# RWKV-7 chunk recurrence: PSUM banks of the triangular-inverse products and the tensor engine's wait for the carried state

A Trainium2 kernel in raw Bass, reviewed for correctness before it was run.

## The reference

~~~python
import jax, jax.numpy as jnp
from jax import lax
import numpy as np
D_MODEL = 1024
BATCH = 1
SEQ = 1024
DEPTH = 2
N_META = 16
A_HEADS = 8
HEAD_DIM = 64
A_WIDTH = A_HEADS * HEAD_DIM
KV_RANK = 256
IDX_HEADS = 4
IDX_DIM = 64
TOPK_MAX = 256
Q_BLOCK = 128
ROPE_THETA = 500000.0
ROT_DIM = HEAD_DIM // 4
B_HEADS = 8
B_HEAD_DIM = 64
B_WIDTH = B_HEADS * B_HEAD_DIM
DECAY_LORA = 64
AAA_LORA = 64
MV_LORA = 32
GATE_LORA = 160
GN_EPS = 64e-5
FFN_HIDDEN = 4 * D_MODEL
NORM_EPS = 1e-6
A_COLS = A_WIDTH + KV_RANK + IDX_HEADS * IDX_DIM + IDX_DIM + IDX_HEADS
B_COLS = 3 * B_WIDTH + DECAY_LORA + AAA_LORA + GATE_LORA
IN_COLS = A_COLS + B_COLS
kernel_name = "hymba_dsa_rwkv7_hybrid_trunk"
def _rmsnorm(x, g):
    x32 = x.astype(jnp.float32)
    y = x32 * lax.rsqrt(jnp.mean(x32 * x32, axis=-1, keepdims=True) + NORM_EPS) * g.astype(jnp.float32)
    return y.astype(x.dtype)
def _layernorm(x, g, b):
    x32 = x.astype(jnp.float32)
    mu = jnp.mean(x32, axis=-1, keepdims=True)
    var = jnp.mean(jnp.square(x32 - mu), axis=-1, keepdims=True)
    return (x32 - mu) * lax.rsqrt(var + NORM_EPS) * g + b
def _split(z, sizes):
    return jnp.split(z, np.cumsum(sizes)[:-1].tolist(), axis=-1)
def _partial_rope(t, cos, sin):
    shp = (t.shape[1],) + (1,) * (t.ndim - 3) + (ROT_DIM // 2,)
    c = cos.reshape(shp)
    s = sin.reshape(shp)
    t1 = t[..., : ROT_DIM // 2]
    t2 = t[..., ROT_DIM // 2: ROT_DIM]
    return jnp.concatenate([t1 * c - t2 * s, t2 * c + t1 * s, t[..., ROT_DIM:]], axis=-1)
def _dsa_attention(q, k, v, qi, ki, wi, topk):
    Bn, T, H, Dh = q.shape
    nblk = -(-T // Q_BLOCK)
    pad = nblk * Q_BLOCK - T
    padT = lambda a: jnp.pad(a, [(0, 0), (0, pad)] + [(0, 0)] * (a.ndim - 2))
    qp, qip, wip = padT(q), padT(qi), padT(wi)
    key_pos = jnp.arange(T)
    bidx = jnp.arange(Bn)[:, None, None]
    scale = Dh ** -0.5
    neg = jnp.finfo(jnp.float32).min
    def block(i):
        start = i * Q_BLOCK
        qb = lax.dynamic_slice_in_dim(qp, start, Q_BLOCK, axis=1)
        qib = lax.dynamic_slice_in_dim(qip, start, Q_BLOCK, axis=1)
        wib = lax.dynamic_slice_in_dim(wip, start, Q_BLOCK, axis=1)
        qpos = start + jnp.arange(Q_BLOCK)
        causal = key_pos[None, :] <= qpos[:, None]
        logits = jnp.einsum('bqhd,bsd->bqhs', qib, ki)
        score = jnp.einsum('bqh,bqhs->bqs', wib, jax.nn.relu(logits))
        score = jnp.where(causal[None], score, -jnp.inf)
        _, idx = lax.top_k(score, topk)
        valid = idx <= qpos[None, :, None]
        ks = k[bidx, idx]
        vs = v[bidx, idx]
        s = jnp.einsum('bqhd,bqkd->bqhk', qb, ks) * scale
        s = jnp.where(valid[:, :, None, :], s, neg)
        p = jax.nn.softmax(s, axis=-1)
        return jnp.einsum('bqhk,bqkd->bqhd', p, vs)
    out = lax.map(block, jnp.arange(nblk))
    return jnp.moveaxis(out, 0, 1).reshape(Bn, nblk * Q_BLOCK, H, Dh)[:, :T]
def _rwkv7_scan(r, decay, k, v, kk, b):
    Bn, T, H, N = r.shape
    xs = tuple(jnp.moveaxis(t, 1, 0) for t in (r, decay, k, v, kk, b))
    def step(S, inp):
        r_t, w_t, k_t, v_t, kk_t, b_t = inp
        sa = jnp.einsum('bhij,bhj->bhi', S, kk_t)
        S = S * w_t[:, :, None, :] - sa[..., None] * b_t[:, :, None, :] + v_t[..., None] * k_t[:, :, None, :]
        y = jnp.einsum('bhij,bhj->bhi', S, r_t)
        return S, y
    S0 = jnp.zeros((Bn, H, N, N), jnp.float32)
    _, y = lax.scan(step, S0, xs)
    return jnp.moveaxis(y, 0, 1)
def _mixer(u, w_in_l, mu_l, kv_norm, w_uk, w_uv, idx_g, idx_b, w0, w2, a0, a2, g2,
           k_k, k_a, r_k, ln_w, ln_b, w_o, v_first, vmix, cos, sin, topk):
    Bn, T, _ = u.shape
    z = (u @ w_in_l).astype(jnp.float32)
    zA, zB = z[..., :A_COLS], z[..., A_COLS:]
    q, ckv, qi, ki, wi = _split(zA, [A_WIDTH, KV_RANK, IDX_HEADS * IDX_DIM, IDX_DIM, IDX_HEADS])
    q = _partial_rope(q.reshape(Bn, T, A_HEADS, HEAD_DIM), cos, sin)
    c = _rmsnorm(ckv, kv_norm)
    k_att = _partial_rope(c @ w_uk, cos, sin)
    v_att = c @ w_uv
    qi = _partial_rope(qi.reshape(Bn, T, IDX_HEADS, IDX_DIM), cos, sin)
    ki = _partial_rope(_layernorm(ki, idx_g, idx_b), cos, sin)
    wi = wi * (IDX_HEADS ** -0.5 * IDX_DIM ** -0.5)
    attn = _dsa_attention(q, k_att, v_att, qi, ki, wi, topk).reshape(Bn, T, A_WIDTH)
    zB_prev = jnp.pad(zB, ((0, 0), (1, 0), (0, 0)))[:, :T]
    zB = zB + (zB_prev - zB) * mu_l
    sizes = [B_WIDTH] * 3 + [DECAY_LORA, AAA_LORA, GATE_LORA] + ([MV_LORA] if vmix is not None else [])
    parts = _split(zB, sizes)
    r, k, v, xw, xa, xg = parts[:6]
    w = -jax.nn.softplus(-(w0 + jnp.tanh(xw) @ w2)) - 0.5
    decay = jnp.exp(-jnp.exp(w))
    a = jax.nn.sigmoid(a0 + xa @ a2)
    g = jax.nn.sigmoid(xg) @ g2
    if vmix is None:
        v_first = v
    else:
        v0, v2 = vmix
        v = v + (v_first - v) * jax.nn.sigmoid(v0 + parts[6] @ v2)
    hd = lambda t: t.reshape(Bn, T, B_HEADS, B_HEAD_DIM)
    kk = hd(k * k_k)
    kk = kk / jnp.maximum(jnp.linalg.norm(kk, axis=-1, keepdims=True), 1e-12)
    k = k * (1.0 + (a - 1.0) * k_a)
    rh, kh, vh = hd(r), hd(k), hd(v)
    y = _rwkv7_scan(rh, hd(decay), kh, vh, kk, kk * hd(a))
    mean = jnp.mean(y, axis=-1, keepdims=True)
    var = jnp.mean(jnp.square(y - mean), axis=-1, keepdims=True)
    y = ((y - mean) * lax.rsqrt(var + GN_EPS)).reshape(Bn, T, B_WIDTH) * ln_w + ln_b
    bonus = jnp.sum(rh * kh * r_k.reshape(B_HEADS, B_HEAD_DIM), axis=-1, keepdims=True) * vh
    y = (y + bonus.reshape(Bn, T, B_WIDTH)) * g
    out = jnp.concatenate([attn, y], axis=-1) @ w_o
    return out.astype(u.dtype), v_first
def setup_inputs(seed: int = 0) -> dict:
    key = jax.random.key(seed)
    ks = iter(jax.random.split(key, 40))
    nrm = lambda shape, scale: jax.random.normal(next(ks), shape, jnp.float32) * scale
    uni = lambda shape, lo, hi: jax.random.uniform(next(ks), shape, jnp.float32, lo, hi)
    gain = lambda shape: 1.0 + nrm(shape, 0.02)
    L1 = DEPTH - 1
    return {
        "x": nrm((BATCH, SEQ, D_MODEL), 1.0),
        "meta_tokens": nrm((N_META, D_MODEL), 1.0),
        "norm_mix_pre": gain((DEPTH, D_MODEL)),
        "norm_mix_post": gain((DEPTH, D_MODEL)),
        "norm_ffn_pre": gain((DEPTH, D_MODEL)),
        "norm_ffn_post": gain((DEPTH, D_MODEL)),
        "w_in": nrm((DEPTH, D_MODEL, IN_COLS), D_MODEL ** -0.5),
        "mu_shift": uni((DEPTH, B_COLS), 0.0, 1.0),
        "kv_norm": gain((DEPTH, KV_RANK)),
        "w_uk": nrm((DEPTH, KV_RANK, HEAD_DIM), KV_RANK ** -0.5),
        "w_uv": nrm((DEPTH, KV_RANK, HEAD_DIM), KV_RANK ** -0.5),
        "idx_k_norm_g": gain((DEPTH, IDX_DIM)),
        "idx_k_norm_b": nrm((DEPTH, IDX_DIM), 0.02),
        "time_w0": uni((DEPTH, B_WIDTH), -6.0, -1.0),
        "time_w2": nrm((DEPTH, DECAY_LORA, B_WIDTH), 0.5 * DECAY_LORA ** -0.5),
        "time_a0": nrm((DEPTH, B_WIDTH), 0.1),
        "time_a2": nrm((DEPTH, AAA_LORA, B_WIDTH), AAA_LORA ** -0.5),
        "time_g2": nrm((DEPTH, GATE_LORA, B_WIDTH), GATE_LORA ** -0.5),
        "time_k_k": 0.85 + nrm((DEPTH, B_WIDTH), 0.02),
        "time_k_a": 1.0 + nrm((DEPTH, B_WIDTH), 0.02),
        "time_r_k": nrm((DEPTH, B_WIDTH), 0.1),
        "ln_x_w": gain((DEPTH, B_WIDTH)),
        "ln_x_b": nrm((DEPTH, B_WIDTH), 0.02),
        "w_in_vmix": nrm((L1, D_MODEL, MV_LORA), D_MODEL ** -0.5),
        "mu_vmix": uni((L1, MV_LORA), 0.0, 1.0),
        "time_v0": nrm((L1, B_WIDTH), 0.1),
        "time_v2": nrm((L1, MV_LORA, B_WIDTH), MV_LORA ** -0.5),
        "w_o": nrm((DEPTH, A_WIDTH + B_WIDTH, D_MODEL), (A_WIDTH + B_WIDTH) ** -0.5),
        "w_up": nrm((DEPTH, D_MODEL, FFN_HIDDEN), D_MODEL ** -0.5),
        "w_down": nrm((DEPTH, FFN_HIDDEN, D_MODEL), FFN_HIDDEN ** -0.5),
    }
def reference(x, meta_tokens, norm_mix_pre, norm_mix_post, norm_ffn_pre, norm_ffn_post,
              w_in, mu_shift, kv_norm, w_uk, w_uv, idx_k_norm_g, idx_k_norm_b,
              time_w0, time_w2, time_a0, time_a2, time_g2, time_k_k, time_k_a, time_r_k,
              ln_x_w, ln_x_b, w_in_vmix, mu_vmix, time_v0, time_v2, w_o, w_up, w_down):
    f32 = jnp.float32
    Bn = x.shape[0]
    topk = min(TOPK_MAX, x.shape[1] // 4)
    meta = jnp.broadcast_to(meta_tokens[None].astype(x.dtype), (Bn, N_META, D_MODEL))
    h = jnp.concatenate([meta, x], axis=1)
    T = h.shape[1]
    pos = jnp.arange(T, dtype=f32)
    inv_freq = ROPE_THETA ** (-jnp.arange(0, ROT_DIM, 2, dtype=f32) / ROT_DIM)
    ang = pos[:, None] * inv_freq[None, :]
    cos, sin = jnp.cos(ang), jnp.sin(ang)
    v_first = None
    for l in range(DEPTH):
        if l == 0:
            w_in_l, mu_l, vmix = w_in[0], mu_shift[0], None
        else:
            w_in_l = jnp.concatenate([w_in[l], w_in_vmix[l - 1]], axis=1)
            mu_l = jnp.concatenate([mu_shift[l], mu_vmix[l - 1]], axis=0)
            vmix = (time_v0[l - 1], time_v2[l - 1])
        u = _rmsnorm(h, norm_mix_pre[l])
        mix, v_first = _mixer(u, w_in_l, mu_l, kv_norm[l], w_uk[l], w_uv[l],
                              idx_k_norm_g[l], idx_k_norm_b[l], time_w0[l], time_w2[l],
                              time_a0[l], time_a2[l], time_g2[l], time_k_k[l], time_k_a[l],
                              time_r_k[l], ln_x_w[l], ln_x_b[l], w_o[l], v_first, vmix,
                              cos, sin, topk)
        h = h + _rmsnorm(mix, norm_mix_post[l]).astype(h.dtype)
        u = _rmsnorm(h, norm_ffn_pre[l])
        f = jnp.square(jax.nn.relu(u @ w_up[l])) @ w_down[l]
        h = h + _rmsnorm(f, norm_ffn_post[l]).astype(h.dtype)
    return h[:, N_META:].astype(x.dtype)
_drawn_inputs = setup_inputs
def setup_inputs(seed=0):
    import zlib
    import numpy as np
    out = dict(_drawn_inputs(seed))
    spreads = {}
    factors = {'norm_ffn_pre': 2.698,
     'norm_ffn_post': 2.825,
     'kv_norm': 5.327,
     'idx_k_norm_g': 2.927,
     'idx_k_norm_b': 3.537,
     'time_v0': 129.557,
     'time_w2': 3.72,
     'time_a0': 2.777,
     'time_k_k': 3.756,
     'time_k_a': 3.585,
     'ln_x_w': 4.196,
     'ln_x_b': 4.359,
     'w_in_vmix': 3.946,
     'mu_vmix': 7.574,
     'time_v2': 3.987}
    for name, (base, spread) in spreads.items():
        noise = np.random.default_rng([zlib.crc32(name.encode()), seed]).standard_normal(out[name].shape)
        drawn = base * np.exp(spread * noise) if base else spread * noise
        out[name] = __import__('jax').numpy.asarray(drawn.astype(out[name].dtype))
    for name, factor in factors.items():
        out[name] = (out[name] * factor).astype(out[name].dtype)
    return out
~~~

## The kernel before

This version passed the check below.

Parts that the change does not touch are left out, as marked.

~~~python
from contextlib import ExitStack, contextmanager
import numpy as np
import concourse.bass as bass
from concourse import mybir
F32 = mybir.dt.float32
I32 = mybir.dt.int32
U8 = mybir.dt.uint8
ALU = mybir.AluOpType
ACT = mybir.ActivationFunctionType
P = 128
D = 1024
KT = D // P
SEQ, META = 1024, 16
T = SEQ + META
DEPTH = 2
SLICES, SW = 3, 348
W = SLICES * SW
CH = 64
NCH = -(-T // CH)
ZW = NCH * CH
HEAD = 64
TOPK = 256
KV = 256
FFN = 4 * D
MT_FFN = FFN // P
QB = 128
NQB = -(-T // QB)
FIRST_SEL = TOPK // QB
NSEL = NQB - FIRST_SEL
RING = 4
NEG = -1.0e30
MASKED = -3.0e38
NORM_EPS, GN_EPS = 1e-6, 64e-5
DECAY = float(np.exp(-0.5))
LEVELS = 6
Z_MISC, Z_KI, Z_QI, Z_C, Z_Q, Z_R, Z_K, Z_V, Z_LORA, Z_XG = 0, 1, 2, 4, 6, 10, 14, 18, 22, 23
NZ = 24
ORDER = [Z_KI, Z_QI, Z_QI + 1, Z_MISC, Z_C, Z_C + 1, *range(Z_Q, Z_R), Z_LORA, Z_XG, *range(Z_K, Z_LORA), *range(Z_R, Z_K)]
K_UNIT = 12
PLAIN = (Z_KI, Z_QI, Z_QI + 1, Z_C, Z_C + 1, *range(Z_Q, Z_Q + 4))
BITS = 31
BITS_AFTER = {8: 1, "val": 3, 9: 2, 10: 2, 11: 3, 12: 2, 13: 3, 14: 2, 15: 3, 16: 2, 17: 3, 18: 2, 19: 3}
assert sum(BITS_AFTER.values()) == BITS
SIGNED = (7, 8)
UNITS = NZ + KT + MT_FFN + KT * (FFN // D)
PARAMS = dict(mix_pre=8, mix_post=8, ffn_pre=8, ffn_post=8, mu=NZ, kvn=2, ig=1, ib=1,
              w0=4, a0=4, kk=4, ka=4, rk=4, lnw=4, lnb=4, v0=4)
PCOL, NP_ = {}, 0
# ... lines 49 to 51 left out
CONSTS = dict(ident=P, ones=P, blockmean=P, center=P, causal=P, ident2=CH, strict=CH, inv0=CH, inv0t=CH,
              levels=(LEVELS - 1) * CH, incl=CH, nincl=CH, reset=ZW, shifts=31, eps=2)
CCOL, NC_ = {}, 0
# ... lines 55 to 57 left out
AUX = dict(w2a2=512, g2a=512, g2b=512, uk=2 * P, uv=2 * HEAD, cos=W, sin=W)
ACOL, NA_ = {}, 0
# ... lines 60 to 62 left out
ITEMS = ("u0", "u1", "center", "u2", "kivar", "u3", "u4", "u5", "u6", "csq", "u7", "u8", "key", "val",
         *(f"u{n}" for n in range(9, 19)), "kk", *(f"u{n}" for n in range(19, NZ)))
ROPES = {"qi0": 5, "qi1": 6, "ki": 7, "q0": 10, "q1": 11, "q2": 12, "q3": 13, "key": 14}
ROPE = {name: j for j, name in enumerate(ROPES)}
ON_DVE = 3
TRI = {name: n % 2 for n, name in enumerate(ITEMS)}
TRI_USES = [sum(t == side for t in TRI.values()) for side in range(2)]
TRI_USE = {name: sum(TRI[m] == TRI[name] for m in ITEMS[:n]) for n, name in enumerate(ITEMS)}
VIRTUAL = [name for name in ITEMS if name[0] != "u"]
ARENA = KT * W + MT_FFN * W
U0, Z0 = 0, KT * W
SC0 = Z0 + NZ * ZW
SEL_W = [min(P * (b + 1), T) for b in range(NQB)]
SC_AT = [sum(SEL_W[FIRST_SEL:b]) for b in range(NQB)]
TAIL0 = SC0 + sum(SEL_W[FIRST_SEL:])
SPLIT, HALF = W // 2, W // 4
SQUARES = FFN // D
PRODUCTS = 7
PAIRS = 2 * SQUARES * KT // 2
# ... lines 82 to 95 left out
PAIR = P // 4
# ... lines 97 to 104 left out
PTW = 2 * (NQB - 1) * P
# ... lines 106 to 109 left out
def chunk_buffers():
    spaces = [[X_S0 + 4 * ZW, Z0], [Z0 + Z_KI * ZW, Z0 + (Z_KI + 1) * ZW],
              [Z0 + Z_LORA * ZW, Z0 + (Z_LORA + 1) * ZW], [X_KK0 + 4 * ZW, ARENA],
              [ARENA, ARENA + 2 * W]]
    sizes = dict(kr0=512, kr1=512, bh=256, kh=256, vh=256, vk=512, bm=256, abt=256, akt=256, m=256, mt=256,
                 x=256, off=256, u=256, s=256, ep0=4 * (CH + 1), ep1=4 * (CH + 1), en=256,
                 lb=256, lk=256)
# ... lines 117 to 122 left out
CB = chunk_buffers()
# ... lines 124 to 188 left out
def trunk(nc, h_in, units, small, params, consts, rope, heads, out):
    with ExitStack() as ctx:
        def sb(name, cols, dt=F32):
            return ctx.enter_context(nc.sbuf_tensor(name, [P, cols], dt))
# ... lines 193 to 204 left out
        ps = ctx.enter_context(nc.psum_tensor("ps", [P, 8, 512], F32))
        h_dram = nc.dram_tensor("h_scratch", (KT, P, W), F32, kind="Internal").ap()
        att_dram = nc.dram_tensor("att_scratch", (P, 4, W), F32, kind="Internal").ap()
        v_dram = nc.dram_tensor("vfirst_scratch", (4, P, T), F32, kind="Internal").ap()
        names = (
# ... lines 210 to 222 left out
            "rwkv_in", "scan_ready", "exp_ready", "bd_ready", "gram_ready", "gram_used", "turned_ready", "pairs_ready", "pairs_used", "km_out",
            "b_turned", "bm_out", "m_ready", "mt_ready", "x_ready", "x_out",
            "mx_ready", "w_ready", "w_out", "u_mm", "u_out", "s_ready", "s_out", "y_out", "rwkv_done",
            "mean_ready", "gn_sq", "bonus_in", "bonus_ready", "gate_ready", "gate_out", "spread_ready", "post_used")
        S = {n: ctx.enter_context(nc.semaphore(n)) for n in names}
        landed = [ctx.enter_context(nc.semaphore(f"unit_landed{k}")) for k in range(RING)]
        h_landed = [ctx.enter_context(nc.semaphore(f"h_landed{k}")) for k in range(KT)]
# ... lines 230 to 326 left out
        NSHIFT = shifted_before(NZ)
        NLOG = len(logits)
# ... lines 329 to 337 left out
        SCORES = maxima[-1]
# ... lines 339 to 395 left out
        def _(pool):
# ... lines 397 to 404 left out
            for l in range(DEPTH):
# ... lines 406 to 431 left out
                def weight_sums(l, q, j):
# ... lines 433 to 439 left out
                    for i, x, y, op in ((1, quarter(b, 0), quarter(b, 1), ALU.add),
                                        (2, w_sum(p, 1), quarter(a, 0), ALU.subtract),
                                        (3, quarter(a, 0), quarter(b, 0), ALU.subtract),
                                        (4, quarter(a, 1), w_sum(p, 2), ALU.subtract)):
                        nc.gpsimd.tensor_tensor(w_sum(p, i), x, y, op).then_inc(S["weights_ready"], 1)
                        pool.wait_ge(S["weights_ready"], w.next("weights_ready"))
# ... lines 446 to 500 left out
        def _(pe):
# ... lines 502 to 557 left out
                   z(Z_KI)[r:r + HEAD, k0:k0 + kn], start=True, stop=True).then_inc(S["logit_ready"], 1)
            def turn(l, name, lhs, src):
                b = tri_bank(name)
                if tri_out(l, name) > 1:
                    pe.wait_ge(tri(name), tri_out(l, name) - 1)
                for s in range(SLICES):
                    ins = mm(ps[:, b + s, 0:SW], lhs, src[:, slice_(s)], start=True, stop=True)
                ins.then_inc(S["virt_done"], 1)
            def pair_sums(l):
                b = tri_bank("kk")
                pe.wait_ge(tri("kk"), tri_out(l, "kk") - 1)
                pe.wait_ge(S["kk_sq"], 4 * (l + 1))
                for s in range(SLICES):
                    for g in range(4):
                        ins = mm(of_pair(ps, g)[:, b + s, 0:SW], pair_sum, z(Z_R + g)[:, slice_(s)], start=True, stop=True)
                ins.then_inc(S["virt_done"], 1)
            def out_of(l, name):
                pe.wait_ge(tri(name), tri_out(l, name))
            def seven(l, q, j):
                p = l * PAIRS + q * KT // 2 + j
                pos, a, b = pair_slots(q, j)
                raw, t = (U0, TU0) if q % 2 == 0 else (HID0, TH0)
                have = sums_of(l, 0 if q % 2 == 0 else 1 + q // 2)
                quarter = lambda k, right: ring[:, k * D + right * 4 * P:k * D + (right + 1) * 4 * P]
                upper, lower = (lambda k, side: side_of(raw, k, side)), (lambda k, side: side_of(raw, 4 + k, side))
                t_ = lambda i: (lambda k: t_at(t, i, k, k + 1)[:, 0])
                fresh = j == 0 and (q == 0 or q % 2 == 1)
                def product(i, lhs, rhs, sums=0, weights=0, ready=None):
                    n = PRODUCTS * p + i
                    if n >= 4:
                        pe.wait_ge(S["acc_free"], n - 3)
                    if fresh and sums:
                        pe.wait_ge(S["sums_ready"], have + sums)
                    if weights:
                        pe.wait_ge(S["weights_ready"], 4 * p + weights)
                    for k in range(KT // 2):
                        if ready:
                            pe.wait_ge(S["u_ready"], ready + k)
                        for s in range(2):
                            ins = mm(acc_at(n)[:, s], lhs[:, k * P:(k + 1) * P], rhs(k)[:, s * HALF:(s + 1) * HALF],
                                     start=(k == 0), stop=(k == KT // 2 - 1))
                    ins.then_inc(S["products"], 1)
                for k in (a, b):
                    pe.wait_ge(landed[k], 16 * ((l * UNITS + pos) // RING + 1))
                first = 2 * KT * l + KT + 1 if fresh and q == 0 else None
                product(0, quarter(a, 0), lambda k: upper(k, 0), sums=1 if q else 0, ready=first)
                product(1, quarter(a, 1), lambda k: lower(k, 0), sums=3 if q else 0, ready=first and first + 4)
                product(2, w_sum(p, 2), t_(2), sums=4, weights=2)
                product(3, w_sum(p, 3), lambda k: upper(k, 1), sums=5, weights=3)
                product(4, w_sum(p, 1), t_(1), weights=1)
                product(5, quarter(b, 1), t_(4), sums=6)
                product(6, w_sum(p, 4), lambda k: lower(k, 1), weights=4)
            ident2 = const("ident2")
            bh, kh, vh, m, mt, x, off, bm, akt, s_, u_, lb, lk = (
                cb4(n) for n in ("bh", "kh", "vh", "m", "mt", "x", "off", "bm", "akt", "s", "u", "lb", "lk"))
            vm, km = cb("vk", 512)[:, 0:256].rearrange("p (g n) -> p g n", g=4), \
                cb("vk", 512)[:, 256:512].rearrange("p (g n) -> p g n", g=4)
            half_bank = lambda b0, b1, g: ps[:, b1 if g > 1 else b0, (g % 2) * CH:(g % 2 + 1) * CH]
            quad = lambda b, g, c0=0, n=CH: ps[:, b, c0 + g * n:c0 + (g + 1) * n]
            def in_quarters(out, lhs, rhs, start=True, stop=True):
                for r in (0, HEAD):
                    ins = mm(out[r:r + HEAD], lhs[r:r + HEAD], rhs[r:r + HEAD], start=start, stop=stop)
                return ins
            def pe_gram(w, odd):
                kr = cb4("kr%d" % odd, P)
                pe.wait_ge(S["bd_ready"], w.next("bd_ready"))
                for g in range(4):
                    in_quarters(quad(6, g, n=P), bh[:, g], kr[:, g])
                    ins = in_quarters(quad(1, g), kr[:, g, 0:CH], bh[:, g])
                ins.then_inc(S["gram_ready"], 1)
            def pe_beside(w, n, odd):
                kr = cb4("kr%d" % odd, P)
                if n == 2:
                    pe.wait_ge(S["y_out"], w.next("y_out"))
                    for g in range(4):
                        ins = in_quarters(quad(3, g, n=P), kh[:, g], kr[:, g])
                    ins.then_inc(S["pairs_ready"], 1)
                if n == 3:
                    pe.wait_ge(S["gram_used"], w.next("gram_used"))
                    for g in range(4):
                        in_quarters(quad(6, g), vh[:, g], ident2)
                        ins = in_quarters(quad(6, g, 256), kh[:, g], ident2)
                    ins.then_inc(S["turned_ready"], 1)
                if n == 4:
                    pe.wait_ge(S["pairs_used"], w.next("pairs_used"))
                    for g in range(4):
                        ins = in_quarters(quad(3, g), bh[:, g], ident2)
                    ins.then_inc(S["b_turned"], 1)
                if n == 5:
                    pe.wait_ge(S["km_out"], w.next("km_out"))
                    for g in range(4):
                        in_quarters(quad(6, g), kr[:, g, 0:CH], s_[:, g], start=True, stop=False)
                        ins = in_quarters(quad(6, g), akt[:, g], vm[:, g], start=False, stop=True)
                    ins.then_inc(S["w_ready"], 1)
            def pe_chunk(w, odd, last=False):
                rt = cb4("kr%d" % odd, P)[:, :, CH:P]
                pairs = lambda half: (2 * half, 2 * half + 1)
                for n in range(1, LEVELS):
                    for half in range(2):
                        pe.wait_ge(S["m_ready"], w.next("m_ready"))
                        for g in pairs(half):
                            ins = in_quarters(half_bank(0, 1, g), off[:, g], m[:, g])
                        ins.then_inc(S["x_ready"], 1)
                    pe_beside(w, n, odd)
                    if n == 1:
                        pe.wait_ge(S["s_out"], w.next("s_out", 2))
                    for half in range(2):
                        pe.wait_ge(S["x_out"], w.next("x_out"))
                        pe.wait_ge(S["mt_ready"], w.next("mt_ready"))
                        if n < LEVELS - 1:
                            for g in pairs(half):
                                ins = in_quarters(half_bank(4, 7, g), mt[:, g], x[:, g])
                            ins.then_inc(S["mx_ready"], 1)
                        for g in pairs(half):
                            ins = in_quarters(half_bank(2, 5, g), x[:, g], mt[:, g])
                        ins.then_inc(S["mx_ready"], 1)
                pe.wait_ge(S["w_out"], w.next("w_out"))
                if not last:
                    pe_gram(w, 1 - odd)
                for half in range(2):
                    pe.wait_ge(S["mt_ready"], w.next("mt_ready"))
                    for g in pairs(half):
                        ins = in_quarters(half_bank(2, 5, g), mt[:, g], akt[:, g])
                    ins.then_inc(S["u_mm"], 1)
                pe.wait_ge(S["bm_out"], w.next("bm_out"))
                for half in range(2):
                    for g in pairs(half):
                        y = quad(3, g)
                        in_quarters(y, s_[:, g], rt[:, g], start=True, stop=False)
                        in_quarters(y, vm[:, g], lk[:, g], start=False, stop=False)
                        in_quarters(half_bank(4, 7, g), km[:, g], vm[:, g], start=True, stop=False)
                        if g % 2 == 0:
                            pe.wait_ge(S["u_out"], w.next("u_out"))
                        in_quarters(half_bank(4, 7, g), bm[:, g], u_[:, g], start=False, stop=True)
                        ins = in_quarters(y, u_[:, g], lb[:, g], start=False, stop=True)
                    ins.then_inc(S["s_ready"], 1)
            def pe_chunks(w):
                pe_gram(w, 0)
                for c in range(NCH):
                    pe_chunk(w, c % 2, last=c == NCH - 1)
            pe.wait_ge(S["consts_in"], 48)
            for l in range(DEPTH):
                base = l * UNITS
                norm_sums(KT, sq_at)
                unit(l, 0)
                unit(l, 1)
                out_of(l, "u0")
                turn(l, "center", const("center"), z(Z_KI))
                unit(l, 2)
                pe.wait_ge(S["ki_sq"], l + 1)
                turn(l, "kivar", const("blockmean"), ki_sq)
                pe.wait_ge(S["small_in"], 32 * (l + 1))
                unit(l, 3)
                unit(l, 4)
                pe.wait_ge(S["z_ready"], l * NSHIFT + 1)
                for b in range(NQB):
                    n = rows(b)
                    ins = nc.tensor.transpose(ps[0:n, 6, 4 * b:4 * b + 4], z(Z_MISC)[64:68, b * QB:b * QB + n],
                                              ident[64:68, 64:68])
                ins.then_inc(S["wi_ready"], 1)
                pe.wait_ge(S["idx_in"], w.next("idx_in"))
                unit(l, 5, range(0, 16))
                unit(l, 6, range(16, 32))
                pe.wait_ge(S["csq_ready"], l + 1)
                b = tri_bank("csq")
                pe.wait_ge(tri("csq"), tri_out(l, "csq") - 1)
                for k in range(2):
                    for s in range(SLICES):
                        ins = mm(ps[:, b + s, 0:SW], const("ones"), zsq[k][:, slice_(s)], start=(k == 0), stop=(k == 1))
                ins.then_inc(S["virt_done"], 1)
                unit(l, 7, range(32, 48))
                unit(l, 8, range(48, NLOG))
                pe.wait_ge(S["c_ready"], l + 1)
                b = tri_bank("key")
                pe.wait_ge(tri("key"), tri_out(l, "key") - 1)
                for s in range(SLICES):
                    for k in range(2):
                        ins = mm(ps[:, b + s, 0:SW], ax("uk", k * P, P), z(Z_C + k)[:, slice_(s)],
                                 start=(k == 0), stop=(k == 1))
                ins.then_inc(S["virt_done"], 1)
                c = tri_bank("val")
                pe.wait_ge(tri("val"), tri_out(l, "val") - 1)
                for b in range(NQB):
                    n = rows(b)
                    for k in range(2):
                        ins = mm(ps[0:n, c + b // 8, (b % 8) * HEAD:(b % 8 + 1) * HEAD],
                                 z(Z_C + k)[:, b * QB:b * QB + n], ax("uv", k * HEAD, HEAD),
                                 start=(k == 0), stop=(k == 1))
                ins.then_inc(S["virt_done"], 1)
                unit(l, 9)
                unit(l, 10)
                unit(l, 11)
                for n in range(12, NZ):
                    unit(l, n)
                    if n == 18:
                        pair_sums(l)
                out_of(l, f"u{NZ - 2}")
                out_of(l, f"u{NZ - 1}")
                pe.wait_ge(S["attn_in"], w.next("attn_in"))
                for u in range(len(jobs) + 2):
                    if u < len(jobs):
                        b, g = jobs[u]
# ... lines 760 to 898 left out
        def _(act):
# ... lines 900 to 967 left out
            def act_chunk(w, i, odd, first=False, last=False):
                for n in range(1, LEVELS):
# ... lines 970 to 973 left out
                    if n == 1:
                        if not first:
                            y_copy(w, i - 1)
                        act.wait_ge(S["s_out"], w.next("s_out", 2))
                        if not last:
                            act_factors(w, i + 1, 1 - odd)
# ... lines 980 to 991 left out
            for l in range(DEPTH):
# ... lines 993 to 1112 left out
                act_chunk(w, 0, 0, first=True)
                with w.loop((NCH - 3) // 2, s_out=4, turned_ready=2, b_turned=2, x_ready=4 * (LEVELS - 1), w_ready=2, u_mm=4,
                            s_ready=4) as i:
                    act_chunk(w, i * 2 + 1, 1)
# ... lines 1117 to 1140 left out
        def _(dve):
            v = nc.vector
            for name, n in (("sq_used", 2), ("s_out", 2)):
                nc.vector.sem_inc(S[name], n)
            w = Tally(dve, S, tile_out=2, s_out=2, y_out=1)
            def do(ins):
                ins.then_inc(S["dve_done"], 1)
# ... lines 1148 to 1184 left out
            def operand_sums(raw, t, i, k0, k1, last=True):
                b11, b12 = parts(raw, k0, k1, 0), parts(raw, k0, k1, 1)
                b21, b22 = parts(raw, 4 + k0, 4 + k1, 0), parts(raw, 4 + k0, 4 + k1, 1)
                if i == 1:
                    ins = v.tensor_tensor(t_at(t, 1, k0, k1), b12, b11, ALU.subtract)
                elif i == 2:
                    ins = v.tensor_tensor(t_at(t, 2, k0, k1), b22, t_at(t, 1, k0, k1), ALU.subtract)
                elif i == 3:
                    ins = v.tensor_tensor(b12, b22, b12, ALU.subtract)
                else:
                    ins = v.tensor_tensor(t_at(t, 4, k0, k1), b21, t_at(t, 2, k0, k1), ALU.subtract)
                do(ins)
                if last:
# ... lines 1198 to 1292 left out
                do(v.tensor_tensor(dst, hi, lo, ALU.bitwise_or))
            def last_step():
                do(v.tensor_scalar(acc_i, pos, 1.0, None, ALU.mult))
                plus(trial_i, acc_i)
                count_ge(selected)
                do(v.scalar_tensor_tensor(acc_i, count, float(TOPK), pos, ALU.is_ge, ALU.is_equal))
                plus(best_i, acc_i)
            def make_mask(b, step):
                j, n, x = b - FIRST_SEL, rows(b), sc(b)[0:rows(b)]
                eq, pre = z(Z_QI)[0:n, 0:SEL_W[b]], z(Z_QI + 1)[0:n, 0:SEL_W[b]]
                t, above, left = (a[0:n, j:j + 1] for a in (best, count, trial))
                if step == 0:
                    do(v.tensor_scalar(eq, x, t, None, ALU.is_equal))
                if step == 1:
                    do(v.tensor_scalar(x, x, t, None, ALU.is_gt, ALU.add, accum_out=above))
                if step == 2:
                    do(v.tensor_scalar(left, above, -1.0, float(TOPK), ALU.mult, ALU.add))
                if step == 3:
                    do(v.tensor_tensor_scan(pre, eq, eq, 0.0, ALU.add, ALU.max))
                if step == 4:
                    do(v.scalar_tensor_tensor(eq, pre, left, eq, ALU.is_le, ALU.mult))
                if step == 5:
                    do(v.tensor_tensor(x, x, eq, ALU.add))
                if step == 6:
                    do(v.tensor_scalar(x, x, -NEG, NEG, ALU.mult, ALU.add))
            def dve_operand(i, odd, name):
                at = bass.ds(i * CH, CH)
                ep, en, kr = cb4("ep%d" % odd, CH + 1), cb4("en", CH), cb4("kr%d" % odd, P)
                if name == "vh":
                    return v.tensor_copy(cb4("vh"), four(Z0 + Z_V * ZW, ZW)[:, :, at])
                dst, src, f = dict(kap=(kr[:, :, 0:CH], X_KK0, ep[:, :, 0:CH]), rt=(kr[:, :, CH:P], Z0 + Z_R * ZW, ep[:, :, 1:]),
                                   bh=(cb4("bh"), X_A0, en), kh=(cb4("kh"), Z0 + Z_K * ZW, en))[name]
                return v.tensor_tensor(dst, four(src, ZW)[:, :, at], f, ALU.mult)
            def over2(ap):
                return ap.unsqueeze(1).broadcast_to([P, 2, ap.shape[1]])
            def new_state(w, odd, half):
                s_ = cb4("s")[:, 2 * half:2 * half + 2]
                dve.wait_ge(S["s_ready"], w.next("s_ready"))
                do(v.tensor_tensor(s_, s_, bank4(7 if half else 4, CH)[:, 0:2], ALU.add))
                decay = cb4("ep%d" % odd, CH + 1)[:, 2 * half:2 * half + 2, CH:CH + 1].broadcast_to([P, 2, CH])
                v.tensor_tensor(s_, s_, decay, ALU.mult).then_inc(S["s_out"], 1)
                dve.wait_ge(S["s_out"], w.next("s_out"))
            def dve_chunk(w, i, odd, first=False, last=False):
                half2 = lambda name, half: cb4(name)[:, 2 * half:2 * half + 2]
                bank2 = lambda b0, b1, half: bank4(b1 if half else b0, CH)[:, 0:2]
                level = lambda n: over4(const("levels")[:, n * CH:(n + 1) * CH])
                ident2 = const("ident2")
                dve.wait_ge(S["gram_ready"], w.next("gram_ready"))
                v.tensor_tensor(cb4("abt"), bank4(6, P)[:, :, 0:CH], over4(const("strict")), ALU.mult)\
                    .then_inc(S["dve_done"], 1)
                abt_done = w.next("dve_done")
                for half in range(2):
                    m = half2("m", half)
                    v.tensor_tensor(m, bank4(1, CH)[:, 2 * half:2 * half + 2], over2(const("inv0")), ALU.mult)\
                        .then_inc(S["dve_done"], 1)
                    m_done = w.next("dve_done")
                    if half == 0:
                        dve.wait_ge(S["dve_done"], abt_done)
                        v.tensor_tensor(cb4("off"), cb4("abt"), level(0), ALU.mult)
                    dve.wait_ge(S["dve_done"], m_done)
                    v.tensor_tensor(m, m, over2(ident2), ALU.add).then_inc(S["m_ready"], 1)
                for half in range(2):
                    mt = half2("mt", half)
                    if not first:
                        dve.wait_ge(S["u_mm"], w.next("u_mm"))
                    do(v.tensor_tensor(mt, half2("abt", half), over2(const("inv0t")), ALU.mult))
                    v.tensor_tensor(mt, mt, over2(ident2), ALU.add).then_inc(S["mt_ready"], 1)
                if not first:
                    new_state(w, 1 - odd, 0)
                    new_state(w, 1 - odd, 1)
                for n in range(1, LEVELS):
                    dve.wait_ge(S["x_ready"], w.next("x_ready", 2))
                    if n < LEVELS - 1:
                        v.tensor_tensor(cb4("off"), cb4("abt"), level(n), ALU.mult)
                    if n == 2:
                        dve.wait_ge(S["pairs_ready"], w.next("pairs_ready"))
                        v.tensor_tensor(cb4("akt"), bank4(3, P)[:, :, 0:CH], over4(const("strict")), ALU.mult)
                    if n == 3 and not last:
                        dve.wait_ge(S["exp_ready"], w.next("exp_ready"))
                        dve_operand(i + 1, 1 - odd, "kap")
                    if n == 4 and not last:
                        dve.wait_ge(S["turned_ready"], w.next("turned_ready"))
                        dve_operand(i + 1, 1 - odd, "kh")
                    if n == 5 and not last:
                        dve.wait_ge(S["b_turned"], w.next("b_turned"))
                        dve_operand(i + 1, 1 - odd, "bh").then_inc(S["bd_ready"], 1)
                    for half in range(2):
                        m, mt = (half2(k, half) for k in ("m", "mt"))
                        if n < LEVELS - 1:
                            dve.wait_ge(S["mx_ready"], w.next("mx_ready"))
                            v.tensor_tensor(m, m, bank2(4, 7, half), ALU.subtract).then_inc(S["m_ready"], 1)
                        dve.wait_ge(S["mx_ready"], w.next("mx_ready"))
                        v.tensor_tensor(mt, mt, bank2(2, 5, half), ALU.subtract).then_inc(S["mt_ready"], 1)
                    if n == 1:
                        v.tensor_tensor(cb4("lb"), bank4(6, P)[:, :, CH:P], over4(const("nincl")), ALU.mult)\
                            .then_inc(S["gram_used"], 1)
                    if n == 2:
                        v.tensor_tensor(cb4("lk"), bank4(3, P)[:, :, CH:P], over4(const("incl")), ALU.mult)\
                            .then_inc(S["pairs_used"], 1)
                    if n == 3 and not last:
                        dve_operand(i + 1, 1 - odd, "rt")
                    if n == 4 and not last:
                        dve_operand(i + 1, 1 - odd, "vh")
            dve.wait_ge(S["consts_in"], 48)
            for l in range(DEPTH):
                normed(l, "mix_pre")
                do(v.tensor_scalar(omm, par(l, "mu", 0, NZ), -1.0, 1.0, ALU.mult, ALU.add))
                dve.sem_inc(S["omm_ready"], 1)
                dve.wait_ge(S["small_in"], 32 * (l + 1))
                if l:
                    dve.wait_ge(S["h_stored"], 16 * KT * 2)
                do(v.memset(arena[:, Z0:Z0 + NZ * ZW].rearrange("p (k n) -> p k n", n=ZW)[:, :, W:ZW], 0.0))
                for tmp in rope_tmp:
                    do(v.memset(tmp, 0.0))
                dve.sem_inc(S["swap_clear"], 1)
                ki = z(Z_KI)
                dve.wait_ge(S["ki_root"], l + 1)
                do(v.scalar_tensor_tensor(ki, ki, par(l, "ig"), ki_rstd, ALU.mult, ALU.mult))
                do(v.tensor_scalar(ki, ki, par(l, "ib"), None, ALU.add))
                dve.sem_inc(S["ki_normed"], 1)
                rope(l, "qi0", z(Z_QI))
                rope(l, "qi1", z(Z_QI + 1))
                rope(l, "ki", ki)
                dve.wait_ge(S["idx_roped"], ON_DVE * (l + 1))
                dve.wait_ge(S["wi_ready"], w.next("wi_ready"))
                do(v.tensor_scalar(wi[:, 0:32], ps[:, 6, 0:32], 1.0 / 16, None, ALU.mult))
                do(v.tensor_scalar(wi[0:rows(8), 32:36], ps[0:rows(8), 6, 32:36], 1.0 / 16, None, ALU.mult))
                dve.sem_inc(S["idx_in"], 1)
                for j, (b, k0, kn, h) in enumerate(logits):
                    n = rows(b)
                    dve.wait_ge(S["relu_ready"], l * NLOG + j + 1)
                    o, r, c = sc(b)[0:n, k0:k0 + kn], relu[j % 4][0:n, 0:kn], wi[0:n, 4 * b + h:4 * b + h + 1]
                    if h == 0:
                        ins = v.tensor_scalar(o, r, c, None, ALU.mult)
                    else:
                        ins = v.scalar_tensor_tensor(o, r, c, o, ALU.mult, ALU.add)
                    ins.then_inc(S["relu_used"], 1)
                    dve.wait_ge(S["relu_used"], l * NLOG + j + 1)
                    if j in (34, 37):
                        k = (j - 34) // 3
                        if k == 0:
                            dve.wait_ge(S["c_root"], l + 1)
                        do(v.scalar_tensor_tensor(z(Z_C + k), z(Z_C + k), par(l, "kvn", k), c_rstd, ALU.mult, ALU.mult))
                        if k:
                            dve.sem_inc(S["c_ready"], 1)
                for b in range(FIRST_SEL, NQB):
                    n = rows(b)
                    d = sc(b)[0:n, b * QB:b * QB + n]
                    do(v.tensor_tensor(d, d, const("causal")[0:n, 0:n], ALU.add))
                first_step()
                searched = 0
                for after, bits in BITS_AFTER.items():
                    for bit in range(searched, searched + bits):
                        bit_step(l, bit)
                    searched += bits
                    if after == 18:
                        dve.wait_ge(S["kk_sums"], w.next("kk_sums"))
                        v.tensor_scalar(kk_rows, kk_rows, 1e-24, None, ALU.max).then_inc(S["kk_max"], 1)
                last_step()
                for step in range(7):
                    make_mask(FIRST_SEL, step)
                dve.wait_ge(S["roped"], 5 * (l + 1))
                dve.wait_ge(S["z_ready"], NSHIFT * (l + 1))
                do(v.tensor_scalar(omka[:, :], par(l, "ka", 0, 4), -1.0, 1.0, ALU.mult, ALU.add))
                do(v.memset(mask01, 0.0))
                do(v.tensor_copy(mask01[:, P:2 * P], const("causal")))
                do(v.memset(qx, 0.0))
                for r in (0, 1):
                    do(v.tensor_copy(qx.rearrange("p (g r q) -> p g r q", g=4, r=2)[HEAD * r:HEAD * (r + 1), :, r],
                                     four(Z0 + Z_Q * ZW, ZW)[HEAD * r:HEAD * (r + 1), :, packed * QB:T]))
                dve.sem_inc(S["attn_in"], 1)
                for u in range(len(jobs) + 3):
                    if u < len(jobs):
                        b, g = jobs[u]
                        k = SEL_W[b]
                        mask = mask01[:, (2 - 1 - b) * P:2 * P] if b < FIRST_SEL else sc(b)
                        if b == packed:
                            dve.wait_ge(S["mask_spread"], w.next("mask_spread", 16 * 7))
                        for r in members(b):
                            at = 16 + 2 * (u % 2) + r
                            c = score_col(u, r)
# ... lines 1474 to 1529 left out
                if l:
                    dve.wait_ge(S["v_in"], w.next("v_in", 64))
                    for g in range(4):
                        do(v.tensor_tensor(vf_at(g), vf_at(g), z(Z_V + g, T), ALU.subtract))
                    for g in range(4):
                        dve.wait_ge(S["lora_out"], outs + 9 + g)
# ... lines 1536 to 1549 left out
                with w.loop((NCH - 3) // 2, exp_ready=2, gram_ready=2, pairs_ready=2, x_ready=4 * (LEVELS - 1),
                            mx_ready=2 * (4 * LEVELS - 6), turned_ready=2, b_turned=2, u_mm=4, s_ready=4, s_out=4,
                            dve_done=2 * 7) as i:
                    dve_chunk(w, i * 2 + 1, 1)
# ... lines 1554 to 1565 left out
                for g in range(4):
# ... lines 1567 to 1569 left out
                    dve.wait_ge(S["mean_ready"], w.next("mean_ready"))
                    v.tensor_tensor(thirds(yv(g)), thirds(yv(g)), banks(SLICES * (g % 2)), ALU.subtract)\
                        .then_inc(S["post_used"], 1)
                for g in range(1, 4):
# ... lines 1574 to 1623 left out
def kernel(**inputs):
# ... lines 1625 to 1671 left out
    args = [nc.dram_tensor(k, a.shape, _mybir.dt.from_np(a.dtype), kind="ExternalInput").ap() for k, a in arrays.items()]
    o = nc.dram_tensor("out", (KT, P, W), _mybir.dt.float32, kind="ExternalOutput").ap()
# ... lines 1674 to 1678 left out
~~~

## The change

The chunked RWKV-7 scan builds a triangular inverse over five levels while the vector engine folds the previous chunk's state update out of PSUM banks 4 and 7. The change puts the inverse's `mt`·`x` product into banks 0 and 1, which are free once `x` has been copied out, so banks 4 and 7 hold only the state update. The tensor engine then needs the new state only where it reads `s_`, so its `s_out` wait moves from level 1 to level 5. The first level can overlap the state update.

~~~diff
--- before.py
+++ after.py
@@ -644,8 +644,9 @@
                         ins = in_quarters(quad(3, g), bh[:, g], ident2)
                     ins.then_inc(S["b_turned"], 1)
                 if n == 5:
                     pe.wait_ge(S["km_out"], w.next("km_out"))
+                    pe.wait_ge(S["s_out"], w.next("s_out", 2))
                     for g in range(4):
                         in_quarters(quad(6, g), kr[:, g, 0:CH], s_[:, g], start=True, stop=False)
                         ins = in_quarters(quad(6, g), akt[:, g], vm[:, g], start=False, stop=True)
                     ins.then_inc(S["w_ready"], 1)
@@ -658,16 +659,14 @@
                         for g in pairs(half):
                             ins = in_quarters(half_bank(0, 1, g), off[:, g], m[:, g])
                         ins.then_inc(S["x_ready"], 1)
                     pe_beside(w, n, odd)
-                    if n == 1:
-                        pe.wait_ge(S["s_out"], w.next("s_out", 2))
                     for half in range(2):
                         pe.wait_ge(S["x_out"], w.next("x_out"))
                         pe.wait_ge(S["mt_ready"], w.next("mt_ready"))
                         if n < LEVELS - 1:
                             for g in pairs(half):
-                                ins = in_quarters(half_bank(4, 7, g), mt[:, g], x[:, g])
+                                ins = in_quarters(half_bank(0, 1, g), mt[:, g], x[:, g])
                             ins.then_inc(S["mx_ready"], 1)
                         for g in pairs(half):
                             ins = in_quarters(half_bank(2, 5, g), x[:, g], mt[:, g])
                         ins.then_inc(S["mx_ready"], 1)
@@ -1379,9 +1378,9 @@
                     for half in range(2):
                         m, mt = (half2(k, half) for k in ("m", "mt"))
                         if n < LEVELS - 1:
                             dve.wait_ge(S["mx_ready"], w.next("mx_ready"))
-                            v.tensor_tensor(m, m, bank2(4, 7, half), ALU.subtract).then_inc(S["m_ready"], 1)
+                            v.tensor_tensor(m, m, bank2(0, 1, half), ALU.subtract).then_inc(S["m_ready"], 1)
                         dve.wait_ge(S["mx_ready"], w.next("mx_ready"))
                         v.tensor_tensor(mt, mt, bank2(2, 5, half), ALU.subtract).then_inc(S["mt_ready"], 1)
                     if n == 1:
                         v.tensor_tensor(cb4("lb"), bank4(6, P)[:, :, CH:P], over4(const("nincl")), ALU.mult)\
~~~

## The check

The check is the build for the chip, then a run in the instruction-level simulator with its race detector on. The run must end, and the outputs must be finite and agree with the reference within bounds. The ways it can end:

A. it passes
B. a data race: two accesses to the same memory (SBUF, PSUM or DRAM) that nothing orders, a PSUM bank conflict among them
C. a semaphore race: a wait that different increments can meet, or an increment or clear that is not ordered with a wait and can change what the wait sees
D. deadlock or hang: instructions wait on each other for ever, whether the build finds the cycle, the simulator stops, or the run times out
E. NaN or inf turns up in an output or on the way
F. wrong values: finite, but they differ from the reference by more than the check allows
G. a read of memory that was never written or still holds another tile's data, or an access out of bounds
H. the build refuses the kernel: no space, an operand or instruction that the hardware rules do not allow, or a check of the builder such as low-precision accumulation
I. the chip stops the program with an error

## The review, before the run

**Banks 0 and 1 inside one level (highest risk).**
- Each half now uses one bank twice per level. PE writes `off`·`m` and increments `x_ready`, `x` is copied out, then PE writes `mt`·`x` over the same columns.
- The overwrite follows `pe.wait_ge(S["x_out"], w.next("x_out"))`, taken once per half. Half 0 touches only bank 0 and half 1 only bank 1.
- While the copy of half 1 still reads bank 1, PE writes banks 0 and 2, so there is no conflict.
- The copy itself is in omitted ScalarE lines. Neither `dve_chunk` nor GpSimd (which has no PSUM port) can be making it. The `x_ready=4 * (LEVELS - 1)` entry of the ScalarE loop gives two waits per level, which fits one copy per half.

**From one level to the next.**
- The DVE instruction reading `bank2(0, 1, half)` itself increments `m_ready`. PE waits for `m_ready` per half before the next `off`·`m` goes into that bank.
- When PE restarts bank 0, DVE may be reading other banks, such as 2, 1 or 5, never 0.
- The last such read is at level 4, and level 5's two `m_ready` waits cover it.

**Bank 1 and the Gram product.**
- `pe_gram` writes `quad(1, g)` for the next chunk after level 5. PE has then passed both level-5 `x_out` waits, and DVE's last read of bank 1 is covered as above.
- DVE reads the Gram from bank 1 in two halves, each before its own `m_ready`. PE writes bank 1 again only after the second; after the first it writes bank 0.

**Banks 4 and 7.**
- Their only writers are now the `km`·`vm` and `bm`·`u_` groups at a chunk's end, and their reader is `new_state`.
- The next write comes after level 5's `s_out` wait, which covers both halves. At level 1 PE can run beside `new_state`, but it then writes only 0, 1, 2 and 5.

**State `s_`.**
- PE reads it in the `kr`·`s_` product at n == 5 and in the `y` product. Both follow the moved wait.
- DVE overwrites it after `s_ready`, which PE increments after the last read.

**Other ordering the early wait might have supplied.**
- Level 1 writes to banks 2 and 5 overwrite `u`. PE already waited for `u_out` per half in the previous chunk.
- Bank 3 at n == 2 waits for `y_out`, bank 6 at n == 3 for `gram_used`, bank 3 at n == 4 for `pairs_used`, and bank 6 at n == 5 for `km_out`.
- `mt` has its own `mt_ready`. `akt` is written before `pairs_used`.
- ScalarE keeps its own `s_out` wait before `act_factors`.

**Counts.**
- `LEVELS` is 6, so `n` runs 1 to 5 and `pe_beside` reaches n == 5 exactly once per chunk. `w.next("s_out", 2)` still advances by 2 per chunk, 34 per layer over 17 chunks.
- PE unrolls its chunks in Python, so no loop allowance changes.
- `mx_ready` stays at 4·4 + 2 = 18 per chunk, matching `2*(4*LEVELS - 6)` = 36 per pair.
- A further `s_out` increment needs this chunk's `s_ready`, which follows the wait, so no later increment can meet it.

**Deadlock.**
- DVE runs `new_state` before any level. PE cannot reach level 5 without DVE's level-4 `m_ready`, so the moved wait is already met when PE gets there.
- In chunk 0 the wait has the same value as before, only later. The layer-1 start relies on unseen lines that the change leaves alone.

**Layout, flags and numerics.**
- `half_bank` puts `g % 2` at column 64·(g % 2), and `bank2` reads the first two 64-column blocks of the same bank.
- Each `mt`·`x` group has start and stop together, so clearing a bank's written-bits harms no open group. DVE reads only freshly written columns.
- The arithmetic is unchanged.

The place deserving the least trust is the second use of banks 0 and 1, because it rests on a ScalarE copy that is not shown. The per-half `x_out` count supports it.

Chances: A 91%, B 4%, C 1%, D 1%, E 0.5%, F 1.5%, G 0.5%, H 0.4%, I 0.1%.

Forecast: A

## The result

The version passed the check.

## An earlier try

An earlier version of this change failed with a data race:

~~~text
PsumBankConflict: PSUM bank conflict (core 0): PE WRITE(ps) and the earlier DVE READ(ps) both use PSUM bank 4, partitions 0-31, and nothing orders them: the earlier instruction is DVE instruction #724 and engine PE is only synchronized with DVE instructions through #721. Two engines may not access one 2048-byte PSUM bank within the same 32-partition quadrant at the same time, reads included and whether or not their bytes overlap (here partitions 0-127 on DVE and 0-63 on PE): the bank is one single-ported RAM per partition and the hardware does not arbitrate. On trn2 the NEFF runs to completion and NRT reports TRAINIUM_NC_ERROR_TYPE_PSUM_COLLISION (NRT_EXEC_COMPLETED_WITH_ERR, code 1004), a colliding read can return corrupted data and a colliding Activation or DVE write is mostly dropped; measured for every pairing of a PE write, an Activation read or write and a DVE read or write in one block, clean across quadrants and across banks. Order the two with a semaphore wait, or put them on different banks. (neuron-cc's scheduler fences such pairs, in a pass concourse does not run; Tile serializes the accesses to each PSUM bank.)
[cut]
~~~

From that version to this one:

~~~diff
--- before.py
+++ after.py
@@ -27,19 +27,18 @@
 NQB = -(-T // QB)
 FIRST_SEL = TOPK // QB
 NSEL = NQB - FIRST_SEL
 RING = 4
 NEG = -1.0e30
 MASKED = -3.0e38
 NORM_EPS, GN_EPS = 1e-6, 64e-5
 DECAY = float(np.exp(-0.5))
 LEVELS = 6
-STATE = 256
 Z_MISC, Z_KI, Z_QI, Z_C, Z_Q, Z_R, Z_K, Z_V, Z_LORA, Z_XG = 0, 1, 2, 4, 6, 10, 14, 18, 22, 23
 NZ = 24
 ORDER = [Z_KI, Z_QI, Z_QI + 1, Z_MISC, Z_C, Z_C + 1, *range(Z_Q, Z_R), Z_LORA, Z_XG, *range(Z_K, Z_LORA), *range(Z_R, Z_K)]
 K_UNIT = 12
 PLAIN = (Z_KI, Z_QI, Z_QI + 1, Z_C, Z_C + 1, *range(Z_Q, Z_Q + 4))
 BITS = 31
 BITS_AFTER = {8: 1, "val": 3, 9: 2, 10: 2, 11: 3, 12: 2, 13: 3, 14: 2, 15: 3, 16: 2, 17: 3, 18: 2, 19: 3}
 assert sum(BITS_AFTER.values()) == BITS
 SIGNED = (7, 8)
@@ -607,19 +606,19 @@
                 product(3, w_sum(p, 3), lambda k: upper(k, 1), sums=5, weights=3)
                 product(4, w_sum(p, 1), t_(1), weights=1)
                 product(5, quarter(b, 1), t_(4), sums=6)
                 product(6, w_sum(p, 4), lambda k: lower(k, 1), weights=4)
             ident2 = const("ident2")
             bh, kh, vh, m, mt, x, off, bm, akt, s_, u_, lb, lk = (
                 cb4(n) for n in ("bh", "kh", "vh", "m", "mt", "x", "off", "bm", "akt", "s", "u", "lb", "lk"))
             vm, km = cb("vk", 512)[:, 0:256].rearrange("p (g n) -> p g n", g=4), \
                 cb("vk", 512)[:, 256:512].rearrange("p (g n) -> p g n", g=4)
-            half_bank = lambda b0, b1, g, c0=0: ps[:, b1 if g > 1 else b0, c0 + (g % 2) * CH:c0 + (g % 2 + 1) * CH]
+            half_bank = lambda b0, b1, g: ps[:, b1 if g > 1 else b0, (g % 2) * CH:(g % 2 + 1) * CH]
             quad = lambda b, g, c0=0, n=CH: ps[:, b, c0 + g * n:c0 + (g + 1) * n]
             def in_quarters(out, lhs, rhs, start=True, stop=True):
                 for r in (0, HEAD):
                     ins = mm(out[r:r + HEAD], lhs[r:r + HEAD], rhs[r:r + HEAD], start=start, stop=stop)
                 return ins
             def pe_gram(w, odd):
                 kr = cb4("kr%d" % odd, P)
                 pe.wait_ge(S["bd_ready"], w.next("bd_ready"))
                 for g in range(4):
@@ -660,41 +659,41 @@
                         for g in pairs(half):
                             ins = in_quarters(half_bank(0, 1, g), off[:, g], m[:, g])
                         ins.then_inc(S["x_ready"], 1)
                     pe_beside(w, n, odd)
                     for half in range(2):
                         pe.wait_ge(S["x_out"], w.next("x_out"))
                         pe.wait_ge(S["mt_ready"], w.next("mt_ready"))
                         if n < LEVELS - 1:
                             for g in pairs(half):
-                                ins = in_quarters(half_bank(4, 7, g), mt[:, g], x[:, g])
+                                ins = in_quarters(half_bank(0, 1, g), mt[:, g], x[:, g])
                             ins.then_inc(S["mx_ready"], 1)
                         for g in pairs(half):
                             ins = in_quarters(half_bank(2, 5, g), x[:, g], mt[:, g])
                         ins.then_inc(S["mx_ready"], 1)
                 pe.wait_ge(S["w_out"], w.next("w_out"))
                 if not last:
                     pe_gram(w, 1 - odd)
                 for half in range(2):
                     pe.wait_ge(S["mt_ready"], w.next("mt_ready"))
                     for g in pairs(half):
                         ins = in_quarters(half_bank(2, 5, g), mt[:, g], akt[:, g])
                     ins.then_inc(S["u_mm"], 1)
                 pe.wait_ge(S["bm_out"], w.next("bm_out"))
                 for half in range(2):
                     for g in pairs(half):
                         y = quad(3, g)
                         in_quarters(y, s_[:, g], rt[:, g], start=True, stop=False)
                         in_quarters(y, vm[:, g], lk[:, g], start=False, stop=False)
-                        in_quarters(half_bank(4, 7, g, STATE), km[:, g], vm[:, g], start=True, stop=False)
+                        in_quarters(half_bank(4, 7, g), km[:, g], vm[:, g], start=True, stop=False)
                         if g % 2 == 0:
                             pe.wait_ge(S["u_out"], w.next("u_out"))
-                        in_quarters(half_bank(4, 7, g, STATE), bm[:, g], u_[:, g], start=False, stop=True)
+                        in_quarters(half_bank(4, 7, g), bm[:, g], u_[:, g], start=False, stop=True)
                         ins = in_quarters(y, u_[:, g], lb[:, g], start=False, stop=True)
                     ins.then_inc(S["s_ready"], 1)
             def pe_chunks(w):
                 pe_gram(w, 0)
                 for c in range(NCH):
                     pe_chunk(w, c % 2, last=c == NCH - 1)
             pe.wait_ge(S["consts_in"], 48)
             for l in range(DEPTH):
                 base = l * UNITS
@@ -1322,19 +1321,19 @@
                     return v.tensor_copy(cb4("vh"), four(Z0 + Z_V * ZW, ZW)[:, :, at])
                 dst, src, f = dict(kap=(kr[:, :, 0:CH], X_KK0, ep[:, :, 0:CH]), rt=(kr[:, :, CH:P], Z0 + Z_R * ZW, ep[:, :, 1:]),
                                    bh=(cb4("bh"), X_A0, en), kh=(cb4("kh"), Z0 + Z_K * ZW, en))[name]
                 return v.tensor_tensor(dst, four(src, ZW)[:, :, at], f, ALU.mult)
             def over2(ap):
                 return ap.unsqueeze(1).broadcast_to([P, 2, ap.shape[1]])
             def new_state(w, odd, half):
                 s_ = cb4("s")[:, 2 * half:2 * half + 2]
                 dve.wait_ge(S["s_ready"], w.next("s_ready"))
-                do(v.tensor_tensor(s_, s_, bank4(7 if half else 4, CH, STATE)[:, 0:2], ALU.add))
+                do(v.tensor_tensor(s_, s_, bank4(7 if half else 4, CH)[:, 0:2], ALU.add))
                 decay = cb4("ep%d" % odd, CH + 1)[:, 2 * half:2 * half + 2, CH:CH + 1].broadcast_to([P, 2, CH])
                 v.tensor_tensor(s_, s_, decay, ALU.mult).then_inc(S["s_out"], 1)
                 dve.wait_ge(S["s_out"], w.next("s_out"))
             def dve_chunk(w, i, odd, first=False, last=False):
                 half2 = lambda name, half: cb4(name)[:, 2 * half:2 * half + 2]
                 bank2 = lambda b0, b1, half: bank4(b1 if half else b0, CH)[:, 0:2]
                 level = lambda n: over4(const("levels")[:, n * CH:(n + 1) * CH])
                 ident2 = const("ident2")
                 dve.wait_ge(S["gram_ready"], w.next("gram_ready"))
@@ -1374,19 +1373,19 @@
                         dve.wait_ge(S["turned_ready"], w.next("turned_ready"))
                         dve_operand(i + 1, 1 - odd, "kh")
                     if n == 5 and not last:
                         dve.wait_ge(S["b_turned"], w.next("b_turned"))
                         dve_operand(i + 1, 1 - odd, "bh").then_inc(S["bd_ready"], 1)
                     for half in range(2):
                         m, mt = (half2(k, half) for k in ("m", "mt"))
                         if n < LEVELS - 1:
                             dve.wait_ge(S["mx_ready"], w.next("mx_ready"))
-                            v.tensor_tensor(m, m, bank2(4, 7, half), ALU.subtract).then_inc(S["m_ready"], 1)
+                            v.tensor_tensor(m, m, bank2(0, 1, half), ALU.subtract).then_inc(S["m_ready"], 1)
                         dve.wait_ge(S["mx_ready"], w.next("mx_ready"))
                         v.tensor_tensor(mt, mt, bank2(2, 5, half), ALU.subtract).then_inc(S["mt_ready"], 1)
                     if n == 1:
                         v.tensor_tensor(cb4("lb"), bank4(6, P)[:, :, CH:P], over4(const("nincl")), ALU.mult)\
                             .then_inc(S["gram_used"], 1)
                     if n == 2:
                         v.tensor_tensor(cb4("lk"), bank4(3, P)[:, :, CH:P], over4(const("incl")), ALU.mult)\
                             .then_inc(S["pairs_used"], 1)
                     if n == 3 and not last:
~~~

## Which parts matter

Each of these was run through the same check:

- the change without its part at lines 648 to 648 (from `for g in range(4):`) of the kernel before: passed the check
- the change without its part at lines 662 to 663 (from `if n == 1:`) of the kernel before: deadlocked ("DeadlockException: Deadlock detected! / simulate(): machine quiescent with 45 timeline(s) still parked — deadlock: /   core 0 I-153: parked on SemWait { wait: SyncWait { sync_type: semaphore, id: 111, ant_name: Some("unit_done"), wait_mode: sem_ge_imm, wait_value: Some(25), wait_reg: None }, receive_overhead_ns: 0 }")
- the change without its part at lines 1383 to 1383 (from `v.tensor_tensor(m, m, bank2(4, 7, half), ALU.subtract).then_inc(S["m_r`) of the kernel before: produced NaN or inf ("NonfiniteError: ps has 656 nan elements, 4.00390625%")

## Why

**Banks 4 and 7 against the vector engine's state read.** The earlier try settles this place. It kept PE's product `half_bank(4, 7, g), mt[:, g], x[:, g]` and gave the state update other columns (`STATE = 256`) of the same banks. It also had no `s_out` wait at level 1.

It failed with `PSUM bank conflict`: a PE write and an earlier DVE read of bank 4. Disjoint columns did not help, because the conflict is per bank and 32-partition quadrant. The report says PE was synchronized with DVE "through #721" while the read was "#724".

If waits take no number, that distance fits the code. #721 is the half-0 addition that raises `mt_ready`, #722 and #723 are the two half-1 `mt` instructions, and #724 is the first `tensor_tensor` of `new_state`. At level 1 PE had waited only for the half-0 `mt_ready`.

In the passing version the product goes to banks 0 and 1. In `pe_chunk`, banks 4 and 7 are then written only by the `km`·`vm` and `bm`·`u_` products at the chunk's end. By then PE has waited for level-1 `m_ready` and `mt_ready`, which DVE raises after both `new_state` calls.

**Banks 0 and 1, now used twice per level.** PE writes `off`·`m`, and `mt`·`x` lands on the same columns only after `pe.wait_ge(S["x_out"], w.next("x_out"))`, taken once per half. Half 0 uses bank 0 and half 1 uses bank 1. The subtraction that reads `bank2(0, 1, half)` itself raises `m_ready`, and PE waits for that per half before the next `off`·`m`. One `x_out` wait before the wrong half would expose a bank still being copied (not run).

**Both ends of the product must name the same bank.** With DVE left on `bank2(4, 7, half)`, the run ended in `ps has 656 nan elements, 4.00390625%`. That share implies an operand of 16,384 elements, the size of one `bank2` read of 128 partitions by 2 by 64. DVE was reading banks into which PE no longer wrote the product. Other reads of one half, such as the one in `new_state`, have the same size, so the message does not name the instruction.

**The `s_out` wait, with its count of 2, cannot be taken twice per chunk.** With the level-1 wait kept as well, the run deadlocked. In code order, PE's wait at `n == 5` stands before the `s_ready` increment at the end of `pe_chunk`. DVE's `new_state` for that chunk runs in the next `dve_chunk` and waits for `s_ready` before it raises `s_out`.

The preset gives 2 and each pair of `new_state` calls gives 2 more. Two PE waits ask for 4 per chunk. If PE's tally starts at 0, chunk 0 asks for 2 and then 4 while only 2 exist. PE waits for `new_state`, which waits for PE's own later increment. The printed parked line names `unit_done`, one of 45 parked timelines, so it does not identify this wait by itself.

**The moved wait is not what keeps the order.** Without the new wait at `n == 5`, and with the old one gone, the check still passed. PE reaches `n == 2` only through level-1 `m_ready`, which follows both `new_state` calls on DVE. In every chunk that runs `new_state`, the state is therefore already ordered by level 5. Chunk 0 runs no `new_state`, and how its state is cleared lies in lines left out.

**Not settled.** The ScalarE copy of `x` lies in lines left out. So does the top-up of `s_out` before layer 1. No run shows whether the overlap saves time.

## On a chip

No chip run is shown, so the result on a chip and any gain in time stay open. The Trainium skill's page "PSUM — Partial Sum Buffer" says that two engines on one bank and quadrant at once raise an error and corrupt data; the semaphores quoted above order the accesses shown, and the simulator's race detector accepted them.

## The review in hindsight

The forecast was right. The deciding steps were the per-bank walk through banks 0 and 1 and the line "At level 1 PE can run beside `new_state`, but it then writes only 0, 1, 2 and 5." That is exactly what separates this version from the earlier try, which still wrote bank 4 there.

The count argument also fits the runs. "A further `s_out` increment needs this chunk's `s_ready`, which follows the wait" describes the cycle that a second wait would form, and the run with both waits deadlocked, though its printed line does not name this semaphore.

One place is true but incomplete, and it does not touch the outcome. For banks 4 and 7 the review wrote "The next write comes after level 5's `s_out` wait, which covers both halves", and for `s_` that both reads "follow the moved wait". This makes the wait look necessary. The run without it passed.

The review held the reason in its deadlock section: PE cannot reach level 5 without DVE's level-4 `m_ready`, so the wait "is already met". Following that one step further would have shown that, in every chunk that runs `new_state`, the `m_ready` chain alone orders the state and the banks.

## What to carry to other kernels

When a change lets two engines overlap, list the PSUM banks each can touch in the new window. Moving to other columns of a shared bank does not separate them, as the earlier try shows. When a product moves to another bank, move its reader too and check that the new bank's previous content has been read out first. When a counted wait is moved, remove the old one, and ask which other semaphores already imply it.
